# A change to a kernel

A Trainium2 kernel in raw Bass. Each change is traced through the code before it is run; then its result is given, and at the end why.

## The inputs

From the reference program:

~~~python
D_MODEL = 1024
BATCH = 1
SEQ = 512
DEPTH = 1
N_META = 16
N_HEADS = 16
HEAD_DIM = 64
D_ATTN = N_HEADS * HEAD_DIM
D_CONV = D_MODEL
CONV_WIDTH = 31
D_FF = 4 * D_MODEL
Q_BLOCK = 128
RMS_EPS = 1e-6
LN_EPS = 1e-5
PART_SIZES = [D_ATTN, D_ATTN, D_ATTN, N_HEADS, 2 * D_CONV, D_MODEL, D_MODEL]
PART_OFFSETS = [int(o) for o in np.cumsum([0] + PART_SIZES)]
N_IN = PART_OFFSETS[-1]
kernel_name = "fox_conformer_parallel_gated_hybrid"
_drawn_inputs = setup_inputs
def setup_inputs(seed: int = 0) -> dict:
    key = jax.random.key(seed)
    ks = jax.random.split(key, 20)
    nrm = lambda k, shape, fan_in: jax.random.normal(k, shape, jnp.float32) * (fan_in ** -0.5)
    gain = lambda k, shape: 1.0 + 0.02 * jax.random.normal(k, shape, jnp.float32)
    small = lambda k, shape: 0.02 * jax.random.normal(k, shape, jnp.float32)
    return {
        "x": jax.random.normal(ks[0], (BATCH, SEQ, D_MODEL), jnp.float32),
        "meta_tokens": jax.random.normal(ks[1], (N_META, D_MODEL), jnp.float32),
        "norm_mix_gain": gain(ks[2], (DEPTH, D_MODEL)),
        "w_in": nrm(ks[3], (DEPTH, D_MODEL, N_IN), D_MODEL),
        "b_forget": jax.random.uniform(ks[4], (DEPTH, N_HEADS), jnp.float32, 1.0, 6.0),
        "w_attn_out": nrm(ks[5], (DEPTH, D_ATTN, D_MODEL), D_ATTN),
        "b_glu": small(ks[6], (DEPTH, 2 * D_CONV)),
        "conv_dw_w": nrm(ks[7], (DEPTH, CONV_WIDTH, D_CONV), CONV_WIDTH),
        "conv_dw_b": small(ks[8], (DEPTH, D_CONV)),
        "conv_ln_gain": gain(ks[9], (DEPTH, D_CONV)),
        "conv_ln_bias": small(ks[10], (DEPTH, D_CONV)),
        "w_conv_out": nrm(ks[11], (DEPTH, D_CONV, D_MODEL), D_CONV),
        "b_conv_out": small(ks[12], (DEPTH, D_MODEL)),
        "w_out": nrm(ks[13], (DEPTH, D_MODEL, D_MODEL), D_MODEL),
        "norm_mlp_gain": gain(ks[14], (DEPTH, D_MODEL)),
        "w_mlp_up": nrm(ks[15], (DEPTH, D_MODEL, D_FF), D_MODEL),
        "w_mlp_down": nrm(ks[16], (DEPTH, D_FF, D_MODEL), D_FF),
        "final_norm_gain": gain(ks[17], (D_MODEL,)),
    }
def setup_inputs(seed=0):
    import zlib
    import numpy as np
    out = dict(_drawn_inputs(seed))
    spreads = {}
    factors = {'norm_mix_gain': 5.721,
     'b_glu': 7.921,
     'conv_dw_b': 14.712,
     'conv_ln_gain': 27.247,
     'conv_ln_bias': 27.649,
     'b_conv_out': 19.56,
     'norm_mlp_gain': 8.851,
     'final_norm_gain': 8.203}
    for name, (base, spread) in spreads.items():
        noise = np.random.default_rng([zlib.crc32(name.encode()), seed]).standard_normal(out[name].shape)
        drawn = base * np.exp(spread * noise) if base else spread * noise
        out[name] = __import__('jax').numpy.asarray(drawn.astype(out[name].dtype))
    for name, factor in factors.items():
        out[name] = (out[name] * factor).astype(out[name].dtype)
    return out
~~~

## The kernel

This version passes the check below. Parts that the changes do not touch are left out, as marked.

~~~python
from contextlib import ExitStack
import concourse.bass as bass
from concourse import mybir
F32 = mybir.dt.float32
F32R = mybir.dt.float32r
ALU = mybir.AluOpType
ACT = mybir.ActivationFunctionType
AX_X = mybir.AxisListType.X
P = 128
D = 1024
KT = D // P
NT = 512
META = 16
T = NT + META
H = 16
HD = 64
PAIRS = H // 2
QT = NT // P
TAPS = 31
HALF = T // 2
FF = 4 * D
BLOCKS = FF // D
RMS_EPS = 1e-6
LN_EPS = 1e-5
MASKED = 1.0e30
O_Q, O_K, O_V, O_F = 0, D, 2 * D, 3 * D
O_GLU = O_F + H
O_GA = O_GLU + 2 * D
O_GC = O_GA + D
PAD = TAPS - 1 - META
UW = PAD + T
# ... lines 32 to 38 stand in the diff
RAW = 4
SPLIT = 2
KT5 = QT + 1
VT = KT5 * P
SHORT_AT, LONG_AT = 0, 4 * P
FIRST_CELL = (0, 2, 0, 4)
CELLS = 9
N_F = 0
N_GLU = 1
N_PAIR = N_GLU + 2 * KT
N_GC = N_PAIR + 4 * PAIRS
N_AO = N_GC + KT
N_CO = N_AO + KT
# ... lines 52 to 62 left out
def build(nc, x, meta_tokens, norm_mix_gain, w_in, b_forget, w_attn_out, b_glu, conv_dw_w, conv_dw_b,
# ... lines 64 to 66 left out
    with ExitStack() as ctx:
        def sb(name, shape, dt=F32):
            return ctx.enter_context(nc.sbuf_tensor(name, shape, dt))
        def sem(name):
            return ctx.enter_context(nc.semaphore(name))
# ... lines 72 to 74 left out
        mid_hi = sb("mid_hi", [P, KT * NT], F32R)
        mid_lo = sb("mid_lo", [P, KT * NT], F32R)
        cv = sb("cv", [P, KT * NT])
        ga = sb("ga", [P, KT * NT])
        in_hi = sb("in_hi", [P, KT * T], F32R)
        in_lo = sb("in_lo", [P, KT * T], F32R)
        with ExitStack() as pairs_only:
            k_a, k_b, q_a, q_b = (pairs_only.enter_context(nc.sbuf_tensor(name, [P, 2, 2, width], F32R))
                                  for name, width in (("k_a", T), ("k_b", T), ("q_a", NT), ("q_b", NT)))
            pt_hi, pt_lo = (pairs_only.enter_context(nc.sbuf_tensor(name, [P, CELLS * P], F32R))
                            for name in ("pt_hi", "pt_lo"))
            v_hl = pairs_only.enter_context(nc.sbuf_tensor("v_hl", [P, KT5, 2, P], F32R))
        res = sb("res", [P, KT * NT])
        bc = sb("bc", [P, 2, NT])
        junk = sb("junk", [P, D])
        mean_w = sb("mean_w", [P, P])
        forget = sb("forget", [P, 3, 544])
# ... lines 92 to 115 left out
        pj = ctx.enter_context(nc.psum_tensor("pj", [P, 2, 1024], F32))
# ... lines 117 to 120 left out
        pV = pj[:, :, :].rearrange("p a b -> p (a b)")[:, 512:512 + VT]
# ... lines 122 to 136 left out
        pads = prob[:, :].rearrange("p (a b) -> p a b", b=P)
# ... lines 138 to 148 left out
        def count(k, it=None, per=0):
            return k if it is None else it * per + k
        def wait(eng, signal, k, it=None, per=0):
            if it is None and k <= 0:
                return
            assert k > 0
            eng.wait_ge(signal, count(k, it, per))
        def par(row, m):
            return prm[:, ds(m * NR + row, 1)]
        def feat(buf, m):
            return buf[:, ds(m * NT, NT)]
        def feat_in(buf, m):
            return buf[:, ds(m * NT, NT)]
        def conv_gate(m):
            return u[:, ds(m * UW, NT)]
        AT = 512 - HALF
        def prod(c, width=NT):
            if width == T:
                return pj[:, c % 2, AT:AT + T]
            return pj[:, 0, 0:NT] if c % 2 == 0 else pj[:, 1, 512:512 + NT]
# ... lines 169 to 189 left out
        s_mm = sem("s_mm")
        s_ev = sem("s_ev")
        s_vev = sem("s_vev")
        s_gev = sem("s_gev")
        s_qh = sem("s_qh")
        s_kh = sem("s_kh")
        s_dup = sem("s_dup")
        s_ql = sem("s_ql")
        s_kl = sem("s_kl")
# ... lines 199 to 216 left out
        s_f = sem("s_f")
        s_decw = sem("s_decw")
# ... lines 219 to 222 left out
        s_conv = sem("s_conv")
# ... lines 224 to 231 left out
        s_pads = sem("s_pads")
        s_pv = sem("s_pv")
        s_vT = sem("s_vT")
        s_vh = sem("s_vh")
        s_vl = sem("s_vl")
# ... lines 237 to 329 left out
        def _(pool):
# ... lines 331 to 340 left out
            for r0, rows, src in ((0, TAPS, conv_dw_w[0]), (R_BGV, 2, b_glu[0].rearrange("(a d) -> a d", d=D)),
                                  (R_CB, 1, conv_dw_b), (R_LG, 1, conv_ln_gain), (R_LB, 1, conv_ln_bias),
                                  (R_CO, 1, b_conv_out), (R_G2, 1, norm_mlp_gain)):
                pool.dma_start(prow[r0:r0 + rows, :], src).then_inc(s_par, 16)
            pool.dma_start(bf[:, :], b_forget.rearrange("a h -> h a")).then_inc(s_bf, 16)
            pool.wait_ge(s_f, 9)
            for part in range(2):
                pool.dma_start(decay_dram[part, :].rearrange("(h t) -> h t", t=T),
                               dec_rows[part]).then_inc(s_decw, 16)
            pool.wait_ge(s_decw, 32)
            def rows_back(pair, slot):
                pool.dma_start(k_b[HD:HD + 2, slot, :, :].rearrange("p h t -> p (h t)"),
                               decay_dram[:, ds(pair * (2 * T), 2 * T)]).then_inc(s_dec[slot], 16)
# ... lines 354 to 356 left out
            def add_conv(m, it=None):
                wait(pool, s_conv, KT * (TAPS_EARLY + TAPS_MID) + TAPS_LATE * (m + 1), it, 2 * TAPS_LATE)
                wait(pool, s_csum, m + 1, it, 2)
                nc.gpsimd.tensor_tensor(conv_sum[:, :], conv_sum[:, :], feat(cv, count(m, it, 2)), ALU.add).then_inc(s_csum, 1)
# ... lines 361 to 366 left out
            pool.wait_ge(s_S, 8 * PAIRS)
# ... lines 368 to 375 left out
        def _(act):
            A = nc.scalar.activation
            def high(c, it=None, per=4):
                wait(act, s_raw[c % RAW], 16 * (c // RAW + 1), it, 16 * per // RAW)
                wait(act, s_mm, c - SPLIT + 1, it, per)
                A(w_hi[:, c % SPLIT, :], raw[:, c % RAW, :], ACT.Copy).then_inc(s_hi, 1)
# ... lines 382 to 385 left out
            def token_root(i, t):
# ... lines 387 to 392 left out
                A(sd[0:n, t:t + 1], ss[0:n, t:t + 1], ACT.Sqrt, bias=eps_rms[0:n, :], scale=1.0 / D).then_inc(s_sd, 1)
            def in_high(i, t):
                act.wait_ge(s_xT, i + 1)
                A(in_cols(in_hi, t), in_psum(t), ACT.Copy).then_inc(s_inhi, 1)
            for i, t in enumerate(ORDER):
# ... lines 398 to 400 left out
                if i == 3:
                    high(0)
# ... lines 403 to 405 left out
            high(1)
            act.wait_ge(s_pT, 1)
            A(prm[:, :], pO7[:, 0:KT * NR], ACT.Copy).then_inc(s_sig, 1)
            act.wait_ge(s_sig, 1)
            high(2)
            act.wait_ge(s_f, 2)
            A(f_e, f_e, ACT.Abs).then_inc(s_f, 1)
            act.wait_ge(s_f, 3)
            A(f_e, f_e, ACT.Exp, scale=-1.0).then_inc(s_f, 1)
            act.wait_ge(s_f, 4)
            A(f_e, f_e, ACT.Ln, bias=ones[0:H, 0:1]).then_inc(s_f, 1)
            with act.Fori(0, KT // 2) as it:
                for j in range(2):
                    m = it * 2 + j
                    act.wait_ge(s_mm, it * 4 + (N_GLU + 2 * j + 1))
                    act.wait_ge(s_u, it * 2 + (j + 1))
                    A(vT[:, 0:T], prod(N_GLU + 2 * j, T), ACT.Sigmoid, bias=par(R_BGS, m)).then_inc(s_sig, 1)
                    high(N_GLU + 2 * j + 2, it)
                    high(N_GLU + 2 * j + 3, it)
            act.wait_ge(s_f, 7)
            A(dec_rows[0], f_m, ACT.Copy).then_inc(s_f, 1)
            def exponential(s, k, it=None):
                U = 8 * k + s
                wait(act, s_max, U + 1, it, 16)
                nk = META + P * (s % QT + 1)
                A(probs(s % QT, 0, nk), probs(s % QT, 0, nk), ACT.Exp, bias=nmax[:, s:s + 1], scale=-1.0,
                  accum_out=rsum[:, s:s + 1]).then_inc(s_exp, 1)
            def normalise(s, k, it=None):
                U = 8 * k + s
                wait(act, s_rinv, U + 1, it, 16)
                nk = META + P * (s % QT + 1)
                A(probs(s % QT, 0, nk), probs(s % QT, 0, nk), ACT.Copy, scale=rinv[:, s:s + 1]).then_inc(s_pn, 1)
            def probs_high(s, k, it=None):
                U = 8 * k + s
                h, q = divmod(s, QT)
                wait(act, s_T, U + 1, it, 16)
                wait(act, s_pv, 4 * k + 2 * h + q // 2, it, 8)
                A(cells(pt_hi, q), turned(q), ACT.Copy).then_inc(s_pth, 1)
            def out_copy(h, k, it=None):
                wait(act, s_pv, 4 * k + 2 * h + 2, it, 8)
                if h == 0:
                    wait(act, s_olo, k, it, 2)
                A(o_sb[h * HD:(h + 1) * HD, :], pO7[HD:P, :], ACT.Copy).then_inc(s_oa, 1)
# ... lines 449 to 502 stand in the diff
            with act.Fori(0, PAIRS // 2 - 1) as it:
# ... lines 504 to 526 stand in the diff
                        A(bc[:, 0, :], pS[:, 0:NT], ACT.Copy).then_inc(s_mus, 1)
                    if k > PAIRS and 3 <= s <= 6:
                        for m in (2 * s - 6, 2 * s - 5):
                            act.wait_ge(s_xc, m + 1)
                            wait(act, s_sqsum, m)
                            A(scratch(m), feat(cv, m), ACT.Square).then_inc(s_sq, 1)
            act.wait_ge(s_var, 1)
            A(bc[:, 1, :], pS[:, NT:2 * NT], ACT.Sqrt, bias=eps_ln[:, :]).then_inc(s_lsd, 1)
            act.wait_ge(s_mm, N_AO)
            A(conv_gate(KT - 1), prod(N_AO - 1), ACT.Copy).then_inc(s_ev, 1)
            act.wait_ge(s_ev, 2)
            def conv_high(m):
                act.wait_ge(s_s, m + 1)
                A(feat_in(in_hi, m), feat(cv, m), ACT.Copy).then_inc(s_chi, 1)
            for m in range(KT):
                if m != 1:
                    high(N_AO + m + 1)
                A(feat(ga, m), feat(ga, m), ACT.Sigmoid).then_inc(s_gas, 1)
                if m == 0:
                    high(N_AO + 2)
                act.wait_ge(s_t, m + 1)
                A(pT[:, m % 2, :], feat(cv, m), ACT.Identity, bias=par(R_LB, m), scale=par(R_LG, m)).then_inc(s_y, 1)
                A(scratch(m), feat(cv, m), ACT.Sigmoid, bias=par(R_LB, m), scale=par(R_LG, m)).then_inc(s_y, 1)
                A(conv_gate(m), conv_gate(m), ACT.Sigmoid).then_inc(s_gcs, 1)
# ... lines 551 to 553 left out
            with act.Fori(0, KT // 4) as it:
                for j in range(4):
                    m = it * 4 + j
                    high(N_CO + j + 1, it)
                    act.wait_ge(s_mix, m + 1)
                    A(feat(mid_hi, m), feat(ga, m), ACT.Copy).then_inc(s_mhi, 1)
            for m in range(KT):
                high(N_WO + m + 1)
                act.wait_ge(s_rT, m + 1)
                A(feat(res, m), pT6 if m % 2 == 0 else pO7, ACT.Copy).then_inc(s_res, 1)
                act.wait_ge(s_ev, N_WO + m - N_AO + 3)
                wait(act, s_hacc, m)
                A(scratch(m), feat(res, m), ACT.Square).then_inc(s_hsq, 1)
                A(feat_in(in_hi, m), feat(res, m), ACT.Copy, scale=par(R_G2, m)).then_inc(s_ghi, 1)
            def mlp(k, it=None, last=False):
                for j in range(KT):
                    c = N_MLP + 2 * KT * k + j
                    if not (k == 0 and j == 1):
                        high(c + 1, it, 2 * KT)
                    if k == 0 and j == 0:
                        act.wait_ge(s_hsum, 1)
                        A(bc[:, 0, :], pS[:, 0:NT], ACT.Sqrt, bias=eps_rms[:, :]).then_inc(s_hsd, 1)
                        high(c + 2)
# ... lines 577 to 579 left out
                    A(feat(mid_hi, j), scratch(j), ACT.Copy).then_inc(s_fhi, 1)
                for j in range(KT):
                    c = N_MLP + 2 * KT * k + KT + j
                    if c + 1 < N_ALL:
                        high(c + 1, it, 2 * KT)
# ... lines 585 to 588 left out
            for t in range(QT):
                act.wait_ge(s_yT, t + 1)
                wait(act, s_yss, t)
                A(junk[:, 0:D], y_psum(t), ACT.Square, accum_out=ss[:, t:t + 1]).then_inc(s_yss, 1)
                act.wait_ge(s_yss, t + 1)
                A(sd[:, t:t + 1], ss[:, t:t + 1], ACT.Sqrt, bias=eps_rms[:, :], scale=1.0 / D).then_inc(s_ysd, 1)
        @block.vector
        def _(dve):
            V = nc.vector
            def low(c, it=None, per=4):
                wait(dve, s_hi, c + 1, it, per)
                V.tensor_tensor(w_lo[:, c % SPLIT, :], raw[:, c % RAW, :], w_hi[:, c % SPLIT, :].bitcast(F32),
# ... lines 601 to 606 stand in the diff
                n = P if t < QT else META
                dve.wait_ge(s_sd, i + 2)
                V.reciprocal(rstd[0:n, t:t + 1], sd[0:n, t:t + 1]).then_inc(s_rstd, 1)
                dve.wait_ge(s_rstd, i + 1)
                V.scalar_tensor_tensor(out=xs_tok[:, t, :] if t < QT else xs_meta,
                                       in0=x_tok[:, t, :] if t < QT else x_meta, scalar=rstd[0:n, t:t + 1],
                                       in1=gain_in[0:n, :], op0=ALU.mult, op1=ALU.mult).then_inc(s_xs, 1)
            def in_low(i, t):
                dve.wait_ge(s_inhi, i + 1)
                V.tensor_tensor(in_cols(in_lo, t), in_psum(t), in_cols(in_hi, t).bitcast(F32),
                                ALU.subtract).then_inc(s_inlo, 1)
            for i, t in enumerate(ORDER):
# ... lines 619 to 621 left out
                if i == 3:
                    low(0)
# ... lines 624 to 626 left out
            low(1)
# ... lines 628 to 630 left out
            dve.wait_ge(s_mm, N_F + 1)
            dve.wait_ge(s_bf, 16)
            V.tensor_scalar(f_e, prod(N_F, T)[0:H, :], bf[:, :], None, ALU.add).then_inc(s_f, 1)
            V.tensor_scalar(f_m, prod(N_F, T)[0:H, :], bf[:, :], 0.0, ALU.add, ALU.min).then_inc(s_f, 1)
            low(2)
            dve.wait_ge(s_f, 5)
            V.tensor_tensor(f_l, f_e, f_m, ALU.subtract).then_inc(s_f, 1)
            dve.wait_ge(s_f, 6)
            dve.wait_ge(s_one, 1)
            V.tensor_tensor_scan(f_m, f_one, f_l, 0.0, ALU.mult, ALU.add).then_inc(s_f, 1)
            def tap(j, m, done):
                dst = feat(cv, m)
                src = u[:, ds(m * UW + j, NT)]
                if j == 0:
                    V.tensor_scalar(dst, src, par(0, m), par(R_CB, m), ALU.mult, ALU.add).then_inc(s_conv, 1)
                else:
                    dve.wait_ge(s_conv, done)
                    V.scalar_tensor_tensor(out=dst, in0=src, scalar=par(j, m), in1=dst, op0=ALU.mult,
                                           op1=ALU.add).then_inc(s_conv, 1)
            with dve.Fori(0, KT // 2) as it:
                for jj in range(2):
                    m = it * 2 + jj
                    g = N_GLU + 2 * jj
                    low(g + 2, it)
                    dve.wait_ge(s_mm, it * 4 + (g + 2))
                    dve.wait_ge(s_sig, it * 2 + (jj + 2))
                    V.scalar_tensor_tensor(out=u[:, ds(m * UW + PAD, T)], in0=prod(g + 1, T), scalar=par(R_BGV, m),
                                           in1=vT[:, 0:T], op0=ALU.add, op1=ALU.mult).then_inc(s_u, 1)
                    dve.wait_ge(s_u, it * 2 + (jj + 2))
                    for j in range(TAPS_EARLY):
                        if j == 3:
                            low(g + 3, it)
# ... lines 663 to 671 stand in the diff
                wait(dve, s_S, U + 1)
                wait(dve, s_T, U - 1)
                V.tensor_tensor_reduce(probs(s % QT, 0, nk), scores(s % QT), mask[:, T - nk:T], 1.0, 3.0e38,
                                       ALU.add, ALU.min, nmax[:, s:s + 1]).then_inc(s_max, 1)
            def sum_reciprocal(s, k):
                U = 8 * k + s
                wait(dve, s_exp, U + 1)
                V.reciprocal(rinv[:, s:s + 1], rsum[:, s:s + 1]).then_inc(s_rinv, 1)
            def probs_low(s, k):
                q = s % QT
                wait(dve, s_pth, 8 * k + s + 1)
                V.tensor_tensor(cells(pt_lo, q), turned(q), cells(pt_hi, q).bitcast(F32),
                                ALU.subtract).then_inc(s_ptl, 1)
            def out_add(h, k):
                wait(dve, s_oa, 2 * k + h + 1)
                o = o_sb[h * HD:(h + 1) * HD, :]
                V.tensor_tensor(o, pO7[0:HD, :], o, ALU.add).then_inc(s_ob, 1)
            def out_low(k):
                wait(dve, s_ohi, k + 1)
                V.tensor_tensor(feat(mid_lo, k), o_sb[:, :], feat(mid_hi, k).bitcast(F32),
                                ALU.subtract).then_inc(s_olo, 1)
# ... lines 693 to 749 stand in the diff
                    V.tensor_tensor(feat(cv, m), feat(cv, m), bc[:, 0, :], ALU.subtract).then_inc(s_xc, 1)
                for m in {5: (SQ_POOL,), 6: range(SQ_POOL + 1, KT)}.get(s, ()):
                    dve.wait_ge(s_sq, m + 1)
                    dve.wait_ge(s_sqsum, m + 1)
                    V.tensor_tensor(sq_sum, sq_sum, scratch(m), ALU.add).then_inc(s_sqsum, 1)
            low(N_AO + 1)
            dve.wait_ge(s_lsd, 1)
            V.reciprocal(bc[:, 1, :], bc[:, 1, :]).then_inc(s_lr, 1)
            dve.wait_ge(s_lr, 1)
            def silu(m):
                dve.wait_ge(s_y, 2 * m + 2)
                V.tensor_tensor(feat(cv, m), pT[:, m % 2, :], scratch(m), ALU.mult).then_inc(s_s, 1)
                dve.wait_ge(s_chi, m + 1)
                V.tensor_tensor(feat_in(in_lo, m), feat(cv, m), feat_in(in_hi, m).bitcast(F32),
                                ALU.subtract).then_inc(s_clo, 1)
            for m in range(KT):
                c = N_AO + m
                V.tensor_tensor(feat(cv, m), feat(cv, m), bc[:, 1, :], ALU.mult).then_inc(s_t, 1)
                if m:
                    low(c + 1)
                if m:
                    silu(m - 1)
                dve.wait_ge(s_mm, c + 1)
                dve.wait_ge(s_gas, m + 1)
                V.tensor_tensor(feat(ga, m), prod(c), feat(ga, m), ALU.mult).then_inc(s_ev, 1)
            silu(KT - 1)
            with dve.Fori(0, KT // 4) as it:
                for j in range(4):
                    m = it * 4 + j
                    c = N_CO + j
                    low(c + 1, it)
                    dve.wait_ge(s_mm, it * 4 + (c + 1))
                    dve.wait_ge(s_gcs, m + 1)
                    V.scalar_tensor_tensor(out=pT[:, j % 2, :], in0=prod(c), scalar=par(R_CO, m), in1=conv_gate(m),
                                           op0=ALU.add, op1=ALU.mult).then_inc(s_ev, 1)
                    dve.wait_ge(s_ev, it * 4 + (c - N_AO + 3))
                    V.tensor_tensor(feat(ga, m), pT[:, j % 2, :], feat(ga, m), ALU.add).then_inc(s_mix, 1)
                    dve.wait_ge(s_mhi, m + 1)
                    V.tensor_tensor(feat(mid_lo, m), feat(ga, m), feat(mid_hi, m).bitcast(F32),
                                    ALU.subtract).then_inc(s_mlo, 1)
            V.memset(bc[:, 1, :], 0.0).then_inc(s_hacc, 1)
            for m in range(KT):
                c = N_WO + m
                low(c + 1)
                dve.wait_ge(s_mm, c + 1)
                dve.wait_ge(s_res, m + 1)
                V.tensor_tensor(feat(res, m), prod(c), feat(res, m), ALU.add).then_inc(s_ev, 1)
# ... lines 797 to 800 left out
                V.scalar_tensor_tensor(out=feat_in(in_lo, m), in0=feat(res, m), scalar=par(R_G2, m),
                                       in1=feat_in(in_hi, m).bitcast(F32), op0=ALU.mult,
                                       op1=ALU.subtract).then_inc(s_glo, 1)
            def mlp(k, it=None, last=False):
                for j in range(KT):
# ... lines 806 to 813 left out
                    wait(dve, s_mm, c + 1, it, 2 * KT)
                    V.scalar_tensor_tensor(out=pT[:, j % 2, :], in0=prod(c), scalar=0.0, in1=bc[:, 0, :],
                                           op0=ALU.max, op1=ALU.mult).then_inc(s_relu, 1)
                    wait(dve, s_fhi, KT * k + j + 1, it, KT)
                    V.tensor_tensor(feat(mid_lo, j), scratch(j), feat(mid_hi, j).bitcast(F32),
                                    ALU.subtract).then_inc(s_flo, 1)
                for j in range(KT):
# ... lines 821 to 825 left out
                    wait(dve, s_mm, c + 1, it, 2 * KT)
                    V.tensor_tensor(feat(res, j), prod(c), feat(res, j), ALU.add).then_inc(s_acc, 1)
# ... lines 828 to 839 left out
            for t in range(QT):
# ... lines 841 to 845 left out
                V.scalar_tensor_tensor(out=y_tok[:, t, :], in0=y_psum(t), scalar=rstd[:, t:t + 1], in1=gain_bc,
                                       op0=ALU.mult, op1=ALU.mult).then_inc(s_y4, 1)
        @block.tensor
        def _(pe):
            mm = nc.tensor.matmul
            total = 3 * KT
            def chunk(c, i0, i1, rhs_hi, rhs_lo, width=NT, first=None):
# ... lines 853 to 869 left out
                if i1 == total:
                    last.then_inc(s_mm, 1)
            def begin(c, it=None, per=4):
                wait(pe, s_lo, c + 1, it, per)
                wait(pe, s_ev, c - N_AO + 1, it, per)
# ... lines 875 to 905 left out
            forget_products(1, 0, KT).then_inc(s_mm, 1)
            with pe.Fori(0, KT // 2) as it:
                for j in range(2):
# ... lines 909 to 914 left out
                    pe.wait_ge(s_f, 2)
                    chunk(g + 1, 0, total, in_hi, in_lo, T)
            def unit_scores(s, k, it=None):
                U = 8 * k + s
                h, q = divmod(s, QT)
                if s == 0:
                    wait(pe, s_dup, 2 * k + 2, it, 4)
                    wait(pe, s_ql, 2 * k + 2, it, 4)
                    wait(pe, s_kl, 2 * k + 2, it, 4)
# ... lines 924 to 927 left out
                dst = scores(q)
                nk = META + P * (q + 1)
                rows = HD + 2
# ... lines 931 to 935 left out
            def unit_transpose(s, k, it=None):
# ... lines 937 to 940 left out
                if q == QT - 1 and U + 2 <= 8 * PAIRS:
# ... lines 942 to 945 left out
            def half_out(h, half, k, it=None):
                q0 = 2 * half
                wait(pe, s_ptl, 8 * k + 4 * h + q0 + 2, it, 16)
                if half == 0:
                    wait(pe, s_vl, k + 1, it, 2)
                    wait(pe, s_ob, 2 * k + h, it, 4)
                dst = pO7[:, q0 * P:(q0 + 2) * P]
                for t in (0, q0 + 2, *range(1, q0 + 2)):
                    for part in (pt_hi, pt_lo):
                        grid = part[:, :].rearrange("p (c n) -> p c n", n=P)
                        first, second = FIRST_CELL[q0] + t, FIRST_CELL[q0 + 1] + t
                        flags = dict(start=t == 0 and part is pt_hi, stop=t == q0 + 1 and part is pt_lo)
                        if t < q0 + 2:
                            last = mm(dst.rearrange("p (c n) -> p c n", n=P), v_hl[:, t, h, :],
                                      grid[:, first:second + 1:second - first, :], **flags)
                        else:
                            last = mm(dst[:, P:2 * P], v_hl[:, t, h, :], grid[:, second, :], **flags)
                last.then_inc(s_pv, 1)
            def values_transpose(k, it=None):
                wait(pe, s_vev, k + 1, it, 2)
                wait(pe, s_vl, k, it, 2)
                for t in range(KT5):
                    last = nc.tensor.transpose(pV[:, t * P:(t + 1) * P], vT[:, t * P:(t + 1) * P], ident[:, :])
                last.then_inc(s_vT, 1)
            CUTS = (0, 4, 7, 11, total // 2)
            def pair_step(s, k, it=None):
                c = N_PAIR + 4 * k + s // 2
                width = T if k < PAIRS and s // 2 in (0, 2) else NT
                at = [total // 2 * (s % 2) + i for i in CUTS]
                if s % 2 == 0:
                    wait(pe, s_lo, c + 1, it, 8)
                    if k < PAIRS:
                        signal, n, per = ((s_kl, 2 * k, 4), (s_gev, k, 2), (s_vev, k + 1, 2), (s_ql, 2 * k + 2, 4))[s // 2]
                    elif c == N_GC:
                        signal, n, per = s_kl, 2 * PAIRS, 0
                    else:
                        signal, n, per = s_gev, c - N_GC + PAIRS - 1, 0
                    wait(pe, signal, n, it, per)
                if k == 0 and s == 2:
                    pe.wait_ge(s_u, KT + 1)
                chunk(c, at[0], at[1], in_hi, in_lo, width)
# ... lines 987 to 1004 stand in the diff
            pe.wait_ge(s_one, 2)
            pe.wait_ge(s_pads, 2)
            for k in range(2):
                for s in range(8):
                    pair_step(s, k)
            with pe.Fori(0, PAIRS // 2 - 1) as it:
                for k in (2, 3):
                    for s in range(8):
                        pair_step(s, k, it)
            for s in range(8):
                pair_step(s, PAIRS)
            for s in range(8):
                pair_step(s, PAIRS + 1)
                if s == 1:
                    pe.wait_ge(s_csum, KT + 1)
                    pe.wait_ge(s_mean, 1)
                    pe.wait_ge(s_max, 8 * PAIRS)
                    mm(pS[:, 0:NT], mean_w[:, :], conv_sum[:, :], start=True, stop=True).then_inc(s_mu, 1)
                if s == 7:
                    pe.wait_ge(s_sqsum, KT + 1)
                    mm(pS[:, NT:2 * NT], mean_w[:, :], sq_sum, start=True, stop=True).then_inc(s_var, 1)
            for n0, hi, lo, ready in ((N_AO, mid_hi, mid_lo, s_olo), (N_CO, in_hi, in_lo, s_clo)):
                with pe.Fori(0, KT // 4) as it:
                    for j in range(4):
                        begin(n0 + j, it)
                        chunk(n0 + j, 0, total, hi, lo,
                              first=(lambda kt: pe.wait_ge(ready, kt + 1)) if j == 0 else None)
# ... lines 1032 to 1040 left out
            def mlp_begin(c, k, j, it, up):
                wait(pe, s_lo, c + 1, it, 2 * KT)
                if k == 0 and up and j < 2:
                    pe.wait_ge(s_ev, c - N_AO + 1)
                elif up and j < 2:
                    wait(pe, s_acc, KT * k - 1 + j, it, KT)
                elif up:
                    wait(pe, s_relu, KT * k + j - 1, it, KT)
                elif j < 2:
# ... lines 1050 to 1052 left out
            def mlp(k, it=None, last=False):
                for j in range(KT):
# ... lines 1055 to 1058 left out
                    if k == 0 and j == 0:
                        pe.wait_ge(s_hacc, KT + 1)
                        mm(pS[:, 0:NT], mean_w[:, :], bc[:, 1, :], start=True, stop=True).then_inc(s_hsum, 1)
# ... lines 1062 to 1118 left out
~~~

## The check

Each version is built for the chip and then run in the instruction-level simulator with its race detector on. The run must end, and the outputs must be finite and agree with the reference within bounds. A version can fail by a data race, a semaphore race, a deadlock, NaN or inf, wrong values, a read of memory that it has not written, or a refusal by the build. The simulator fills memory that was never written with NaN and refuses most reads of bytes that still belong to an earlier tile.

## Change 1, to the kernel above

~~~diff
--- before.py
+++ after.py
@@ -32,7 +32,7 @@
 TAPS_EARLY = 10
 TAPS_MID = 2
 TAPS_LATE = TAPS - TAPS_EARLY - TAPS_MID
-TAPS_STEP = (2, 4, 1, 3, 1, 4, 0, 4)
+TAPS_STEP = (3, 3, 3, 1, 2, 2, 2, 3)
 MID_STEP = (0, 0, 3, 3, 1, 3, 3, 3)
 assert sum(TAPS_STEP) == TAPS_LATE and sum(MID_STEP) == KT * TAPS_MID
 SQ_POOL = 5
@@ -449,54 +449,76 @@
             def out_high(k, it=None):
                 wait(act, s_ob, 2 * k + 2, it, 4)
                 A(feat(mid_hi, count(k, it, 2)), o_sb[:, :], ACT.Copy).then_inc(s_ohi, 1)
-            def pair_step(s, k, it=None):
+            def projection_out(s, k, it=None):
                 c = N_PAIR + 4 * k + s // 2
-                attention_head(s, k, it)
-                if s % 2 == 0 and c > N_PAIR:
-                    wait(act, s_mm, c, it, 8)
-                if s == 0 and k > 0:
-                    A(feat(ga, count(k - 1, it, 2)), prod(c - 1), ACT.Copy).then_inc(s_gev, 1)
                 if s == 3:
                     if k == 0:
                         act.wait_ge(s_u, KT + 1)
                     wait(act, s_vl, k, it, 2)
                     A(vT[:, 0:T], prod(c - 1, T), ACT.Copy).then_inc(s_vev, 1)
-                if s in (4, 6):
-                    dst, width, scale, done = (q_a, NT, -HD ** -0.5, s_qh) if s == 4 else (k_a, T, 1.0, s_kh)
-                    for h in range(2):
-                        A(dst[0:HD, k % 2, h, :], prod(c - 1, width)[h * HD:(h + 1) * HD, :], ACT.Copy,
-                          scale=scale).then_inc(done, 1)
-                attention_tail(s, k, it)
+                elif s % 2 == 0 and c > N_PAIR:
+                    wait(act, s_mm, c, it, 8)
+                    if s == 0:
+                        A(feat(ga, count(k - 1, it, 2)), prod(c - 1), ACT.Copy).then_inc(s_gev, 1)
+                    elif s in (4, 6):
+                        dst, width, scale, done = (q_a, NT, -HD ** -0.5, s_qh) if s == 4 else (k_a, T, 1.0, s_kh)
+                        for h in range(2):
+                            A(dst[0:HD, k % 2, h, :], prod(c - 1, width)[h * HD:(h + 1) * HD, :], ACT.Copy,
+                              scale=scale).then_inc(done, 1)
+            def second_copy(s, k, it=None):
                 if s == 4:
+                    if k == 0:
+                        act.wait_ge(s_f, 9)
                     wait(act, s_qh, 2 * k + 2, it, 4)
                     A(q_b[0:HD, k % 2, :, :], q_a[0:HD, k % 2, :, :].bitcast(F32), ACT.Copy).then_inc(s_dup, 1)
                 if s == 6:
                     wait(act, s_kh, 2 * k + 2, it, 4)
                     A(k_a[HD:P, k % 2, :, :], k_a[0:HD, k % 2, :, :].bitcast(F32), ACT.Copy).then_inc(s_dup, 1)
-                if s % 2 == 0 and c > N_PAIR:
-                    high(c + 1, it, 8)
-            def attention_head(s, k, it=None):
-                if s == 0 and k >= 2:
-                    normalise(7, k - 2, it)
-                if s > 0 and 1 <= k <= PAIRS:
-                    normalise(s - 1, k - 1, it)
+            def turned_out(s, k, it=None):
                 if s < 2 and k >= 2:
                     probs_high(s + 6, k - 2, it)
                 if s >= 2 and 1 <= k <= PAIRS:
                     probs_high(s - 2, k - 1, it)
-                if s == 2 and k >= 2:
-                    out_copy(1, k - 2, it)
-                if s == 3 and k >= 2:
-                    out_high(k - 2, it)
-                if s == 6 and 1 <= k <= PAIRS:
-                    out_copy(0, k - 1, it)
-            def attention_tail(s, k, it=None):
-                if s == 2 and 1 <= k <= PAIRS:
-                    wait(act, s_vT, k, it, 2)
-                    wait(act, s_pv, 4 * (k - 1), it, 8)
-                    A(v_hl[:, :, :, 0:HD], pV.rearrange("p (t h d) -> p t h d", h=2, d=HD), ACT.Copy).then_inc(s_vh, 1)
-                if 1 <= k <= PAIRS:
+            def values_high(k, it=None):
+                wait(act, s_vT, k + 1, it, 2)
+                wait(act, s_pv, 4 * k, it, 8)
+                A(v_hl[:, :, :, 0:HD], pV.rearrange("p (t h d) -> p t h d", h=2, d=HD), ACT.Copy).then_inc(s_vh, 1)
+            def pair_step(s, k, it=None):
+                c = N_PAIR + 4 * k + s // 2
+                live = 1 <= k <= PAIRS
+                if s == 0:
+                    projection_out(s, k, it)
+                    turned_out(s, k, it)
+                elif s == 2:
+                    turned_out(s, k, it)
+                    if k >= 2:
+                        out_copy(1, k - 2, it)
+                    projection_out(s, k, it)
+                elif s == 3:
+                    turned_out(s, k, it)
+                    if k >= 2:
+                        out_high(k - 2, it)
+                    if k < PAIRS:
+                        projection_out(s, k, it)
+                elif s == 6:
+                    if live:
+                        out_copy(0, k - 1, it)
+                    turned_out(s, k, it)
+                    projection_out(s, k, it)
+                else:
+                    turned_out(s, k, it)
+                    if s == 4:
+                        projection_out(s, k, it)
+                if s % 2 == 0 and c > N_PAIR:
+                    high(c + 1, it, 8)
+                if live:
                     exponential(s, k - 1, it)
+                if live and s == 2:
+                    values_high(k - 1, it)
+                if k < PAIRS:
+                    second_copy(s, k, it)
+                if live:
+                    normalise(s, k - 1, it)
             for k in range(2):
                 for s in range(8):
                     pair_step(s, k)
@@ -504,23 +526,42 @@
                 for k in (2, 3):
                     for s in range(8):
                         pair_step(s, k, it)
-            for k in (PAIRS, PAIRS + 1):
+            def gate_out(s, k):
+                c = N_PAIR + 4 * k + s // 2
+                act.wait_ge(s_mm, c)
+                if c == N_GC:
+                    A(feat(ga, KT - 1), prod(c - 1), ACT.Copy).then_inc(s_gev, 1)
+                else:
+                    m = c - 1 - N_GC
+                    act.wait_ge(s_conv, KT * (TAPS_EARLY + TAPS_MID) + TAPS_LATE * (m + 1))
+                    A(conv_gate(m), prod(c - 1), ACT.Copy).then_inc(s_gev if c < N_AO - 1 else s_ev, 1)
+            for s in range(8):
+                k = PAIRS
+                c = N_PAIR + 4 * k + s // 2
+                if s == 6:
+                    out_copy(0, k - 1)
+                turned_out(s, k)
+                if s == 2:
+                    out_copy(1, k - 2)
+                if s == 3:
+                    out_high(k - 2)
+                if s % 2 == 0:
+                    gate_out(s, k)
+                    high(c + 1)
+                exponential(s, k - 1)
+                if s == 2:
+                    values_high(k - 1)
+                normalise(s, k - 1)
+            for k in (PAIRS + 1,):
                 for s in range(8):
                     c = N_PAIR + 4 * k + s // 2
-                    attention_head(s, k)
+                    turned_out(s, k)
+                    if s == 2:
+                        out_copy(1, k - 2)
+                    if s == 3:
+                        out_high(k - 2)
                     if s % 2 == 0:
-                        act.wait_ge(s_mm, c)
-                        if c == N_GC:
-                            A(feat(ga, KT - 1), prod(c - 1), ACT.Copy).then_inc(s_gev, 1)
-                        else:
-                            m = c - 1 - N_GC
-                            act.wait_ge(s_conv, KT * (TAPS_EARLY + TAPS_MID) + TAPS_LATE * (m + 1))
-                            A(conv_gate(m), prod(c - 1), ACT.Copy).then_inc(
-                                s_gev if c < N_AO - 1 else s_ev, 1)
-                    if s % 2 == 0 and k > PAIRS:
-                        high(c + 1)
-                    attention_tail(s, k)
-                    if s % 2 == 0 and k == PAIRS:
+                        gate_out(s, k)
                         high(c + 1)
                     if k > PAIRS and s == 2:
                         act.wait_ge(s_mu, 1)
@@ -601,6 +642,8 @@
                                 ALU.subtract).then_inc(s_lo, 1)
             V.memset(f_one, 1.0).then_inc(s_one, 1)
             V.memset(vT[:, T:VT], 0.0).then_inc(s_one, 1)
+            for cell in (3, 8):
+                V.memset(pads[:, cell, META:P], 0.0).then_inc(s_pads, 1)
             V.memset(q_b[HD:HD + 2, :, :, :].bitcast(F32), -1.0).then_inc(s_one2, 1)
             dve.wait_ge(s_g1, 16)
             def scale_tokens(i, t):
@@ -663,9 +706,6 @@
                         tap(j, m, it * (2 * TAPS_EARLY) + (jj * TAPS_EARLY + j))
             dve.wait_ge(s_f, 8)
             V.tensor_tensor(dec_rows[1], f_m, dec_rows[0].bitcast(F32), ALU.subtract).then_inc(s_f, 1)
-            dve.wait_ge(s_decw, 32)
-            for cell in (3, 8):
-                V.memset(pads[:, cell, META:P], 0.0).then_inc(s_pads, 1)
             def row_least(s, k):
                 U = 8 * k + s
                 nk = META + P * (s % QT + 1)
@@ -693,57 +733,105 @@
             def taps(s, k, first, last):
                 for i in range(sum(TAPS_STEP[:s]) + first, sum(TAPS_STEP[:s]) + last):
                     tap(TAPS_EARLY + TAPS_MID + i, k - 1, KT * (TAPS_EARLY + TAPS_MID) + TAPS_LATE * (k - 1) + i)
-            def attention_head(s, k):
+            def turned_low(s, k):
                 if s < 2 and k >= 2:
                     probs_low(s + 6, k - 2)
                 if s >= 2 and 1 <= k <= PAIRS:
                     probs_low(s - 2, k - 1)
-                if s == 2 and k >= 2:
-                    out_add(1, k - 2)
-                if s == 6 and 1 <= k <= PAIRS:
-                    out_add(0, k - 1)
-                if s == 3 and k >= 2:
-                    out_low(k - 2)
+            def projection_low(s, k):
+                c = N_PAIR + 4 * k + s // 2
+                hi, dst, rows, width, scale, ready, done = (
+                    (q_a, q_a, slice(HD, P), NT, -HD ** -0.5, s_qh, s_ql) if s == 4 else
+                    (k_a, k_b, slice(0, HD), T, 1.0, s_kh, s_kl))
+                for h in range(2):
+                    wait(dve, ready, 2 * k + 2)
+                    V.scalar_tensor_tensor(out=dst[rows, k % 2, h, :], in0=prod(c - 1, width)[h * HD:(h + 1) * HD, :],
+                                           scalar=scale, in1=hi[0:HD, k % 2, h, :].bitcast(F32), op0=ALU.mult,
+                                           op1=ALU.subtract).then_inc(done, 1)
+            def values_low(k):
+                wait(dve, s_vh, k + 1)
+                V.tensor_tensor(v_hl[:, :, :, HD:P], pV.rearrange("p (t h d) -> p t h d", h=2, d=HD),
+                                v_hl[:, :, :, 0:HD].bitcast(F32), ALU.subtract).then_inc(s_vl, 1)
+            def first_step(s):
+                c = N_PAIR + s // 2
+                if s in (4, 6):
+                    projection_low(s, 0)
+                if s % 2 == 0 and s > 0:
+                    low(c + 1)
+                for i in range(sum(MID_STEP[:s]), sum(MID_STEP[:s + 1])):
+                    j, m = divmod(i, KT)
+                    tap(TAPS_EARLY + j, m, KT * (TAPS_EARLY + j) if j == 0 else KT * TAPS_EARLY + i - KT + 1)
             def pair_step(s, k):
                 c = N_PAIR + 4 * k + s // 2
-                attention_head(s, k)
-                early = TAPS_STEP[s] // 2
-                if 1 <= k <= PAIRS:
-                    taps(s, k, 0, early)
+                if s == 0:
+                    taps(s, k, 0, 1)
                     row_least(s, k - 1)
-                if s in (4, 6) and k < PAIRS:
-                    hi, dst, rows, width, scale, ready, done = (
-                        (q_a, q_a, slice(HD, P), NT, -HD ** -0.5, s_qh, s_ql) if s == 4 else
-                        (k_a, k_b, slice(0, HD), T, 1.0, s_kh, s_kl))
-                    for h in range(2):
-                        wait(dve, ready, 2 * k + 2)
-                        V.scalar_tensor_tensor(out=dst[rows, k % 2, h, :],
-                                               in0=prod(c - 1, width)[h * HD:(h + 1) * HD, :], scalar=scale,
-                                               in1=hi[0:HD, k % 2, h, :].bitcast(F32), op0=ALU.mult,
-                                               op1=ALU.subtract).then_inc(done, 1)
-                if s == 2 and 1 <= k <= PAIRS:
-                    wait(dve, s_vh, k)
-                    V.tensor_tensor(v_hl[:, :, :, HD:P], pV.rearrange("p (t h d) -> p t h d", h=2, d=HD),
-                                    v_hl[:, :, :, 0:HD].bitcast(F32), ALU.subtract).then_inc(s_vl, 1)
-                if s % 2 == 0 and c > N_PAIR:
+                    turned_low(s, k)
+                    taps(s, k, 1, 2)
                     low(c + 1)
-                if k == 0:
-                    for i in range(sum(MID_STEP[:s]), sum(MID_STEP[:s + 1])):
-                        j, m = divmod(i, KT)
-                        tap(TAPS_EARLY + j, m, KT * (TAPS_EARLY + j) if j == 0 else KT * TAPS_EARLY + i - KT + 1)
-                if 1 <= k <= PAIRS:
-                    if early < TAPS_STEP[s]:
-                        taps(s, k, early, early + 1)
                     sum_reciprocal(s, k - 1)
-                    taps(s, k, early + 1, TAPS_STEP[s])
-            for k in range(PAIRS + 1):
+                    taps(s, k, 2, 3)
+                elif s == 2:
+                    taps(s, k, 0, 2)
+                    turned_low(s, k)
+                    row_least(s, k - 1)
+                    taps(s, k, 2, 3)
+                    sum_reciprocal(s, k - 1)
+                    if k >= 2:
+                        out_add(1, k - 2)
+                    low(c + 1)
+                    values_low(k - 1)
+                elif s == 3:
+                    row_least(s, k - 1)
+                    turned_low(s, k)
+                    if k >= 2:
+                        out_low(k - 2)
+                    sum_reciprocal(s, k - 1)
+                    taps(s, k, 0, 1)
+                elif s == 4:
+                    taps(s, k, 0, 1)
+                    turned_low(s, k)
+                    row_least(s, k - 1)
+                    taps(s, k, 1, 2)
+                    sum_reciprocal(s, k - 1)
+                    if k < PAIRS:
+                        projection_low(s, k)
+                    low(c + 1)
+                elif s == 6:
+                    taps(s, k, 0, 2)
+                    out_add(0, k - 1)
+                    turned_low(s, k)
+                    row_least(s, k - 1)
+                    if k < PAIRS:
+                        projection_low(s, k)
+                    sum_reciprocal(s, k - 1)
+                    low(c + 1)
+                elif s == 7:
+                    row_least(s, k - 1)
+                    turned_low(s, k)
+                    taps(s, k, 0, 1)
+                    sum_reciprocal(s, k - 1)
+                    taps(s, k, 1, 3)
+                else:
+                    taps(s, k, 0, 1)
+                    turned_low(s, k)
+                    row_least(s, k - 1)
+                    taps(s, k, 1, TAPS_STEP[s])
+                    sum_reciprocal(s, k - 1)
+            for s in range(8):
+                first_step(s)
+            for k in range(1, PAIRS + 1):
                 for s in range(8):
                     pair_step(s, k)
             k = PAIRS + 1
             for s in range(8):
                 if s % 2 == 0:
                     low(N_PAIR + 4 * k + s // 2 + 1)
-                attention_head(s, k)
+                turned_low(s, k)
+                if s == 2:
+                    out_add(1, k - 2)
+                if s == 3:
+                    out_low(k - 2)
                 if s == 2:
                     dve.wait_ge(s_mus, 1)
                 for m in {2: range(5), 4: range(5, KT)}.get(s, ()):
@@ -987,18 +1075,17 @@
                 if 1 <= k <= PAIRS:
                     unit_scores(s, k - 1, it)
                 chunk(c, at[1], at[2], in_hi, in_lo, width)
-                if s == 1 and k >= 2:
-                    half_out(1, 1, k - 2, it)
-                if 1 <= k <= PAIRS:
-                    if s == 2:
-                        values_transpose(k - 1, it)
-                    if s in (3, 5, 7):
-                        half_out(*((0, 0), (0, 1), (1, 0))[(s - 3) // 2], k - 1, it)
+                if s == 2 and 1 <= k <= PAIRS:
+                    values_transpose(k - 1, it)
                 chunk(c, at[2], at[3], in_hi, in_lo, width)
                 if s == 0 and k >= 2:
                     unit_transpose(7, k - 2, it)
                 if s > 0 and 1 <= k <= PAIRS:
                     unit_transpose(s - 1, k - 1, it)
+                if s == 1 and k >= 2:
+                    half_out(1, 1, k - 2, it)
+                if s in (3, 5, 7) and 1 <= k <= PAIRS:
+                    half_out(*((0, 0), (0, 1), (1, 0))[(s - 3) // 2], k - 1, it)
                 chunk(c, at[3], at[4], in_hi, in_lo, width)
             pe.wait_ge(s_sig, KT + 1)
             pe.wait_ge(s_one2, 1)
~~~

### Trace

1. Hunks in order.
 - `TAPS_STEP` is redistributed.
 - ACT: `projection_out`, `second_copy`, `turned_out` and `values_high` replace head and tail. `normalise(s)` moves into its own step, and `second_copy` gains `act.wait_ge(s_f, 9)`.
 - ACT k=8 and k=9 are split, using `gate_out`.
 - DVE: the `pads` memsets (cells 3 and 8 of `prob`) move to the start, and `dve.wait_ge(s_decw, 32)` goes.
 - DVE: pair steps are written out one by one; step functions `turned_low`, `projection_low`, `values_low` and `first_step` appear.
 - PE: `half_out` moves behind `unit_transpose`.

2. Tap totals. 3+3+3+1+2+2+2+3 = 19, and `TAPS_LATE` = 31-10-2 = 19. Ranges run: s0 0-1,1-2,2-3; s1 0-1,1-3; s2 0-2,2-3; s3 0-1; s4 0-1,1-2; s5 0-1,1-2; s6 0-2; s7 0-1,1-3. No tap is lost or repeated, and each `done` value follows the flat index. `s_conv` per k still rises by 19.

3. Can `normalise(s)` in its own step block? It waits `s_rinv` U+1, which DVE gives after `s_exp` U+1, and ACT issues the exponential first.
 - At s=2, DVE runs `turned_low`, `row_least(2)`, `sum_reciprocal`, then `out_add`, `low`, `values_low`. ACT has `values_high` between exponential and normalise; it needs `s_vT` k, from PE step 2 with no need for `s_pn` of unit 2.
 - At s=6, DVE runs `projection_low` before the reciprocal, and ACT's `s_kh` increments precede its exponential.
 - At s=0, `low(c + 1)` needs `s_hi`; `high(c + 1)` also precedes the exponential.
 No cycle forms here.

4. Normalise reads and overwrites the exponential's output on one engine. The `s_rinv` wait implies the exponential finished, because DVE's reciprocal waited for it. Unit 7 is normalised at step 7 rather than in the next k; k=8 is included in both loops, so 64 units are covered.

5. PE step 3, k=1: `unit_transpose(2)` now precedes `half_out(0, 0)`. The transpose's product needs normalise(2), from ACT step 2. `half_out` waits `s_ptl` 2, DVE step 3 `turned_low`, which needs `s_pth` 2 and `s_T` 2, PE step 2. DVE step 3 first does `row_least(3)`, waiting `s_S` 4 (PE step 3, earlier) and `s_T` 2. This is met. Step 4 in ACT waits `s_mm` of the chunk that ends PE step 3; nothing in that PE step needs ACT step 4. Some waits of `unit_transpose` are left out, but its operands fit this order.

6. Step 0 with k=2: ACT waits `s_mm` first, which needs PE step 7 complete. That step's `half_out(1, 0)` needs `s_ptl` 6, given in DVE step 7, and `s_ob` 1, given in step 6. Both precede. Step 1 `half_out(1, 1, 0)` needs `s_ptl` 8: `probs_low(7, 0)` in DVE step 1. ACT step 2 `out_copy(1, 0)` needs `s_pv` 4, PE step 1.

7. `pt_hi` reuse: ACT step 4 waits `s_pv` 4(k-1)+1 (PE step 3); step 6 waits +2 (step 5); the next step 0 waits +3 (step 7). The halves keep that order.

8. PSUM banks of `pj`: the V product (odd c, width T) covers columns 1272 to 1799, banks 2 and 3; `pV` covers 512 to 1151, banks 1 and 2. Could ACT's V read meet DVE's `values_low` in bank 2? `projection_out(3)` waits `s_vl` k before reading. The missing `s_mm` wait at s=3 is supplied by s=2, which waits the same c. PE's next width-T chunk at s=4 waits `s_vev` k+1, so it follows both readers. The Trainium skill's PSUM page makes two engines in one bank and quadrant an error; these waits separate them.

9. `gate_out` at k=8: s=0 gives `s_gev` 8, and PE s=2 waits c-N_GC+7 = 8. At k=9, s=6, m=6 waits 96+133 `s_conv`, all reached by the end of k=8. PE's increments and ACT's counts match. Each `high` is issued once per chunk.

10. The removed `s_decw` wait. Formerly PE could not start a pair before `s_pads` 2, so every pair write came after the decay DMAs. Now it can. The stack layout matters: after `pairs_only` closes, `res` (4096 words), `bc` (1024), `junk` (1024), `mean_w` (128) cover words 0 to 6271; `k_a`, `k_b`, `q_a` are 2112+2112+2048 = 6272 words. If the allocator stacks, `forget` begins exactly at `q_b`. So ACT's first `q_b[0:HD]` write would hit the forget rows.

11. What closes that? `second_copy` at k=0 waits `s_f` 9, the last DVE operation on `f_m` and `dec_rows[1]`. That orders the copy behind every compute access. It does not order it behind the pool DMAs that read `dec_rows`; those are known finished only at `s_decw` 32. Do `dec_rows` lie in `forget`? Their definition is left out. The `.bitcast(F32)` on `dec_rows[0]` marks an F32R buffer, while `forget` is F32, which points to another buffer, such as `pt_hi` and `pt_lo`. Those are first written at k=1, behind scores that need decay rows brought back after `s_decw`. The question stays open on an unseen line, leaning to safe.

12. The earlier `pads` memset: it needs `prob` cells 3 and 8 to be idle at the start. `prob`'s allocation is left out. No printed early line writes it, and `row_least` writes only nk columns. PE still waits `s_pads` 2. If decay rows were there, the pads would carry finite values instead of zeros.

13. Weighing: counts, wait cycles and bank order all close. The riskiest new access is ACT's `q_b` copy at k=0, closed for compute by `act.wait_ge(s_f, 9)`; a data race with the decay DMA is the main remaining chance. The forecast is a pass.

Verdict before the run: it passes the check (chance of passing: 66 in 100).

### Result

The version passed the check. It also gave the right result on a Trainium2 chip.

## Why change 1 passed

A near version failed with a data race:

~~~text
RaceCondition: Single-core race (core 0)
WRITE(q_b) without proper synchronization with prior op READ(forget) which is DVE instruction #133, but this WRITE is only synchronized with DVE instructions through #125.
Prior Instruction I-2329 : DVE TensorTensor wait:S[s_f]>=8 out=[dt.float32r@pt_lo_set:[[1152, 16], [1, 528]]] in=[dt.float32@forget_set+544:[[1632, 16], [1, 528]], dt.float32@pt_hi_set:[[1152, 16], [1, 528]]] op=AluOpType.subtract  update:S[s_f]++1
Current Instruction I-750 : ACT Activation wait:S[s_qh]>=2 out=[dt.float32r@q_b_set:[[2048, 64], [1, 1024]]] in=[dt.float32@q_a_set:[[2048, 64], [1, 1024]], 0, 1, 0] func=ActivationFunctionType.Copy  update:S[s_dup]++1
~~~

From that version to this one:

~~~diff
--- before.py
+++ after.py
@@ -468,4 +468,6 @@
             def second_copy(s, k, it=None):
                 if s == 4:
+                    if k == 0:
+                        act.wait_ge(s_f, 9)
                     wait(act, s_qh, 2 * k + 2, it, 4)
                     A(q_b[0:HD, k % 2, :, :], q_a[0:HD, k % 2, :, :].bitcast(F32), ACT.Copy).then_inc(s_dup, 1)
~~~

The easiest place to break it is the early start of the pair steps. The `pads` memsets used to stand behind `dve.wait_ge(s_decw, 32)`, and PE waits `pe.wait_ge(s_pads, 2)` before its first pair. That chain kept every copy of a pair's products behind the forget and decay work. The change moves the memsets to the start and drops the DVE wait, so `s_pads` no longer says anything about `forget`.

By the printed allocations, `k_a`, `k_b` and `q_a` take 2112 + 2112 + 2048 = 6272 words, and `res`, `bc`, `junk` and `mean_w` take 4096 + 1024 + 1024 + 128 = 6272. Hence `q_b` overlays `forget`, which the near version's message confirms: I-750, ACT's copy into `q_b`, was not ordered after I-2329, DVE's subtract that reads `forget` and raises `s_f` to 9. ACT was synchronised with DVE only through #125, before #133.

This version adds only `if k == 0: act.wait_ge(s_f, 9)` ahead of that copy. DVE issues the subtract before its first pair step, after ACT's earlier increment to 8, so the wait can be met. The rule, from the message, is that a write over aliased bytes must be synchronised with the earlier read.

The trace in hindsight. The forecast was right. Steps 10 and 11 decided it: the overlay of `q_b` on `forget`, and the `s_f` 9 wait that orders the copy. Step 11 left open whether `dec_rows` lie in `forget`; the message prints `pt_hi_set` and `pt_lo_set` for them, as the step guessed from the bitcast. Its order between the decay DMAs and the first writes of those tiles rests on left-out lines for the `s_dec` wait, and the pass agrees with it. Step 12 rested on the left-out allocation of `prob`; step 5 left some waits of `unit_transpose` unseen. The pass in the simulator reports no race or deadlock at either place.

To carry over. When a memset is moved earlier and the semaphore wait before it is dropped, list every write that the old wait held back through that semaphore, and check each against tensors that share its bytes after a closed allocation scope.
